# A change to a kernel

A Trainium2 kernel in Tile. Each change is traced through the code before it is run; then its result is given, and at the end why.

## The inputs

From the reference program:

~~~python
D_MODEL = 1024
BATCH = 1
SEQ = 1024
DEPTH = 1
EPS = 1e-6
POOL_WINDOWS = (2, 4, 8, 16)
N_POOL_GROUPS = len(POOL_WINDOWS)
POOL_WIDTH = D_MODEL // 2
POOL_GC = POOL_WIDTH // N_POOL_GROUPS
HEAD_DIM = 64
N_Q_HEADS = (D_MODEL // 2) // HEAD_DIM
N_KV_HEADS = 2
GROUP = N_Q_HEADS // N_KV_HEADS
ATTN_WIDTH = N_Q_HEADS * HEAD_DIM
KV_WIDTH = N_KV_HEADS * HEAD_DIM
WINDOW = 128
BLOCK = 128
NEG_INF = -1e30
ROPE_THETA = 500000.0
ROT_DIM = HEAD_DIM // 4
N_BRANCHES = 2
GATE_WIDTH = N_BRANCHES * D_MODEL
IN_SPLITS = (POOL_WIDTH, POOL_WIDTH + ATTN_WIDTH, POOL_WIDTH + ATTN_WIDTH + KV_WIDTH,
             POOL_WIDTH + ATTN_WIDTH + 2 * KV_WIDTH)
IN_WIDTH = POOL_WIDTH + ATTN_WIDTH + 2 * KV_WIDTH + GATE_WIDTH
D_FF = 4 * D_MODEL
kernel_name = "hybrid_pool_swa_sink_gated_block"
_drawn_inputs = setup_inputs
def setup_inputs(seed: int = 0) -> dict:
    key = jax.random.key(seed)
    ks = jax.random.split(key, 16)
    nrm = jax.random.normal
    f32 = jnp.float32
    def gain(k):
        return 1.0 + 0.1 * nrm(k, (DEPTH, D_MODEL), f32)
    return {
        "x": nrm(ks[0], (BATCH, SEQ, D_MODEL), f32),
        "g_mix_pre": gain(ks[1]),
        "w_in": nrm(ks[2], (DEPTH, D_MODEL, IN_WIDTH), f32) * D_MODEL ** -0.5,
        "b_in": 0.02 * nrm(ks[3], (DEPTH, IN_WIDTH), f32),
        "w_pool": nrm(ks[4], (DEPTH, N_POOL_GROUPS, POOL_GC, POOL_GC), f32) * POOL_GC ** -0.5,
        "pool_scale": 1.0 + 0.1 * nrm(ks[5], (DEPTH, POOL_WIDTH), f32),
        "attn_sinks": 0.5 * nrm(ks[6], (DEPTH, N_Q_HEADS), f32),
        "w_branch_pool": nrm(ks[7], (DEPTH, POOL_WIDTH, D_MODEL), f32) * POOL_WIDTH ** -0.5,
        "w_branch_attn": nrm(ks[8], (DEPTH, ATTN_WIDTH, D_MODEL), f32) * ATTN_WIDTH ** -0.5,
        "w_out": nrm(ks[9], (DEPTH, D_MODEL, D_MODEL), f32) * D_MODEL ** -0.5,
        "g_mix_post": gain(ks[10]),
        "g_mlp_pre": gain(ks[11]),
        "w_up": nrm(ks[12], (DEPTH, D_MODEL, D_FF), f32) * D_MODEL ** -0.5,
        "w_down": nrm(ks[13], (DEPTH, D_FF, D_MODEL), f32) * D_FF ** -0.5,
        "g_mlp_post": gain(ks[14]),
    }
def setup_inputs(seed=0):
    import zlib
    import numpy as np
    out = dict(_drawn_inputs(seed))
    spreads = {}
    factors = {'b_in': 3.3, 'attn_sinks': 8.0}
    for name, (base, spread) in spreads.items():
        noise = np.random.default_rng([zlib.crc32(name.encode()), seed]).standard_normal(out[name].shape)
        drawn = base * np.exp(spread * noise) if base else spread * noise
        out[name] = __import__('jax').numpy.asarray(drawn.astype(out[name].dtype))
    for name, factor in factors.items():
        out[name] = (out[name] * factor).astype(out[name].dtype)
    return out
~~~

## The kernel

This version passes the check below. Parts that the changes do not touch are left out, as marked.

~~~python
import numpy as np
from contextlib import ExitStack
import concourse.bass as bass
import concourse.tile as tile
from concourse import mybir
from concourse._compat import with_exitstack
F32 = mybir.dt.float32
F32R = mybir.dt.float32r
AF = mybir.ActivationFunctionType
ALU = mybir.AluOpType
AX = mybir.AxisListType
P = 128
S = 1024
D = 1024
NT = S // P
NK = D // P
EPS = 1e-6
NEG = -1e30
WINDOWS = (2, 4, 8, 16)
# ... lines 20 to 40 left out
def block_kernel(ctx: ExitStack, tc, xt, x, consts, vecs, sinks, b_qkv, g_post, g_mlp_post,
# ... lines 42 to 45 left out
    bcp = ctx.enter_context(tc.tile_pool(name="bcp", bufs=2))
# ... lines 47 to 51 left out
    z_dram, u_dram = (spill[i:j] for i, j in ((0, 16), (16, 20)))
    cnt = [0]
    def nm(s):
        cnt[0] += 1
        return f"{s}_{cnt[0]}"
# ... lines 57 to 60 left out
    yp_pool = tc.tile_pool(name="yy", bufs=4, side="right")
    yy = yp_pool.__enter__()
    ga_ = ctx.enter_context(tc.tile_pool(name="ga", bufs=6))
    ap_pool = tc.tile_pool(name="ap", bufs=1)
    ap_ = ap_pool.__enter__()
    def at(tag, bufs, shape, dt=F32):
        return ap_.tile([P] + shape, dt, tag=tag, name=nm(tag), bufs=bufs)
    def bank(tag, shape=None):
        return psum["pool"].tile([P] + (shape or [512]), F32, tag=tag, name=nm(tag), bufs=psum["bufs"][tag])
    def small(n=8, tag="sm"):
        return sp.tile([P, n], F32, tag=tag, name=nm(tag))
    def flat(t):
        return t.rearrange("p a b -> p (a b)")
    def f32(ap):
        return ap.bitcast(F32)
    def split(hi, lo, src, eng=dve, first=None):
        if first is None:
            act.copy(hi, src)
        else:
            first.tensor_copy(hi, src)
        eng.tensor_tensor(lo, src, f32(hi), ALU.subtract)
# ... lines 82 to 137 left out
    def bcast(src, n):
        t = bcp.tile([P, 1024], F32, tag="bc", name=nm("bc"))
        nc.sync.dma_start(t[:, :n], src.unsqueeze(0).broadcast_to([P, n]))
        return t
    xpool = tc.tile_pool(name="xp", bufs=16, side="right", reuse_waits="tile")
# ... lines 143 to 147 left out
    def mm_q(n, k, bq):
        for j, (xh, h) in enumerate(PASSES):
            pe.matmul(bq, xs_[k][n // 4][:, xh, n % 4 * P:(n % 4 + 1) * P], wq[k][:, h, :],
                      start=k == 0 and j == 0, stop=k == NK - 1 and j == 2)
    def bkv_of(n):
        return bkv[n // 2 * 2][:, n % 2, :] if n < 4 else bkv[n][:, 0, :]
    def mm_kv(n, k, joint=False):
        for j, (xh, h) in enumerate(PASSES):
            pe.matmul(bkv_of(n), xs_[k][n // 4][:, xh, n % 4 * P:(n % 4 + 1) * P],
                      wkv[k // 2][:, h, k % 2, :], start=k == 0 and j == 0 and not (joint and n % 2),
                      stop=k == NK - 1 and j == 2 and not (joint and n % 2 == 0))
    bq01 = bank("sc", [2, 512])
    bq = {0: bq01[:, 0, :], 1: bq01[:, 1, :], 2: bank("mm"), 3: bank("mm")}
    bkv = {0: bank("at", [2, 256]), 2: bank("at", [2, 256])}
    bz = bank("mm")
    for j in range(11):
        pe.matmul(bz, zeros[:, 0, :P], zeros[:, 0, :], start=j == 0, stop=j == 10)
    def token_square(n):
        t = at("s8", 3, [D])
        nc.sync.dma_start(t, x[n])
        act.activation(t, t, AF.Square, accum_out=ssq[:, n:n + 1])
    for k in range(NK):
        xs = at("s4", 4, [S])
        ws = stage([768]) if k else ws_first
        if k < 2:
            nc.sync.dma_start(xs[:, :512], xt[k][:, :512])
            if k:
                nc.sync.dma_start(ws, w_qkv[k])
            else:
                nc.sync.dma_start(vec, vecs)
                nc.sync.dma_start(ws[:, 512:], w_qkv[k][:, 512:])
            nc.sync.dma_start(xs[:, 512:], xt[k][:, 512:])
        else:
            nc.sync.dma_start(xs, xt[k])
            nc.sync.dma_start(ws, w_qkv[k])
        halves_ = [xp.tile([P, 2, 512], F32R, tag="x", name=nm("x")) for _ in range(2)]
        gk = vec[:, V_G + k:V_G + k + 1]
        q = wslot([2, 512]) if k < 6 else ga_.tile([P, 2, 512], F32R, tag="ga", name=nm("wq"))
        if k % 2 == 0:
            wkv.append(ga_.tile([P, 2, 2, 256], F32R, tag="ga", name=nm("wkv")))
        kv = wkv[-1]
        for th, t in enumerate(halves_):
            c = slice(th * 512, (th + 1) * 512)
            act.activation(t[:, 0, :], xs[:, c], AF.Identity, scale=gk)
            dve.scalar_tensor_tensor(t[:, 1, :], xs[:, c], gk, f32(t[:, 0, :]), ALU.mult, ALU.subtract)
            if th == 0:
                split(q[:, 0, :], q[:, 1, :], ws[:, :512])
                split(kv[:, 0, k % 2, :], kv[:, 1, k % 2, :], ws[:, 512:])
        if k >= 2:
            token_square(k - 2)
        xs_.append(halves_)
        wq.append(q)
# ... lines 200 to 209 left out
    khi = at("khi", 1, [S], F32R)
    klo = at("klo", 1, [S], F32R)
# ... lines 212 to 214 left out
    def pre_qkv(n):
        tf = yy.tile([P, 1024], F32, tag="y", name=nm("y")) if n in (2, 3) else at("qkv", 3, [1024])
# ... lines 217 to 229 left out
        eng.tensor_tensor(rot[:, :, 0, :], a[:, :, 0, :], b[:, :, 1, :], ALU.subtract)
        eng.tensor_tensor(rot[:, :, 1, :], a[:, :, 1, :], b[:, :, 0, :], ALU.add)
    vfs = {}
    def split_v(src, tag, bufs):
        t = at(tag, bufs, [2, 2, HD], F32R)
        split(t[:, :, 0, :], t[:, :, 1, :], src, pool, pool)
        return t.rearrange("p a l d -> p a (l d)")
    def post_qkv(n):
        tf = tfs.pop(n)
        t = tf[:, :768].rearrange("p (h d) -> p h d", d=HD)
        if n:
            bt, bk = bank("at"), bank("at")
        else:
            b = bank("sc", [2, 512])
# ... lines 244 to 247 left out
        qt = at("qt", 2, [2, 512], F32R)
        split(qt[:, 0, :], qt[:, 1, :], bt)
        ks = slice(n * P, (n + 1) * P)
        split(khi[:, ks], klo[:, ks], bk[:, :P])
        qts[n] = qt
        vf = at("vf", 3, [2, HD])
# ... lines 254 to 256 left out
        if n:
            dv = at("df", 1, [2, HD])
            pool.tensor_tensor(dv, vf, vfs.pop(n - 1), ALU.subtract)
# ... lines 260 to 264 left out
    def score(n, g):
# ... lines 266 to 268 left out
        if g == 0:
            scores[n] = at("s8", 3, [2, 4, P])
        s4 = scores[n][:, :, 2 * g:2 * g + 2, :]
        sb = bank("sc", [2, 2, 256])
# ... lines 273 to 282 left out
    def score_prev(n, g):
        s4, other = prev.pop((n, g))
# ... lines 285 to 298 left out
    def softmax_scale(n):
        s8, nmx, es, den = soft.pop(n)
# ... lines 301 to 304 left out
    def attend_t(n):
        s8 = scores.pop(n)
        pt = [at("s4", 4, [NH, P], F32R) for _ in range(2)]
        for kv in range(2):
            b = bank("at", [4, P])
            for m in range(4):
                pe.transpose(b[:, m], s8[:, kv, m], ident)
            split(*(t[:, 4 * kv:4 * kv + 4] for t in pt), b)
        probs[n] = pt, None
    def attend_own(n):
        if n:
            pt = probs[n][0]
            pc = [at("s4", 4, [NH, P], F32R) for _ in range(2)]
            for t, s in zip(pc, pt):
                dve.tensor_tensor(t, f32(s), own_t.unsqueeze(1).broadcast_to([P, NH, P]), ALU.mult)
            probs[n] = pt, pc
    def attend_v(n):
        pt, pc = probs.pop(n)
        yt = yy.tile([P, 2, 4, P], F32, tag="y", name=nm("yt"))
        terms = ((vs[n - 1], pt), (dvs[n], pc)) if n else ((vs[0], pt),)
        rows = y_dram[n // 4][:, :, n % 4 * P:(n % 4 + 1) * P]
        for kv in range(2):
            yb = bank("at", [4, P])
            mms = [(v, p) for v, pp in terms for p in pp]
            for j, (v, p) in enumerate(mms):
                pe.matmul(flat(yb), v[:, kv, :], flat(p[:, 4 * kv:4 * kv + 4]), start=j == 0, stop=j == len(mms) - 1)
# ... lines 331 to 335 left out
    rb = bcp.tile([P, 1024], F32, tag="bc", name="rb_all")
    def make_rb(th):
        b = bank("mm")
# ... lines 339 to 342 left out
    def load_w(src, shape):
        ws = stage(shape)
        nc.sync.dma_start(ws, src)
        hi, lo = wslot(shape), wslot(shape)
        split(hi, lo, ws)
        return hi, lo
# ... lines 349 to 357 left out
    OPERAND = {1: "B11", 2: "B21", 3: "B22", 4: "T4", 5: "T1", 6: "T2", 7: "T3"}
    class Pairs:
        def __init__(self, src, big, result, close_first, close0, close1):
# ... lines 361 to 363 left out
            self.raw, self.w, self.sums, self.f0, self.b1 = {}, {}, {}, {}, {}
        def sum_tile(self, p):
            return ga_.tile([P, 2, 4, P], F32, tag="ga", name=nm("ws"))
        def load(self, f, t=None):
            t = stage([NK, P]) if t is None else t
            nc.sync.dma_start(t, self.src[f])
            self.raw[f] = t
        def operand(self, p, i):
            r0, r1_ = self.raw[2 * p], self.raw.get(2 * p + 1)
            if i in (5, 6, 3):
                if p not in self.sums:
                    self.sums[p] = self.sum_tile(p)
                    dve.tensor_tensor(self.sums[p][:, 0], r1_[:, :4], r1_[:, 4:], ALU.add)
                src, s2 = self.sums[p][:, 0], self.sums[p][:, 1]
                if i == 6:
                    dve.tensor_tensor(s2, src, r0[:, :4], ALU.subtract)
                    src = s2
                elif i == 3:
                    src = r0[:, 4:]
                    dve.tensor_tensor(src, src, s2, ALU.subtract)
            elif i == 7:
                src = r0[:, :4]
                dve.tensor_tensor(src, r0[:, :4], r1_[:, :4], ALU.subtract)
            else:
                src = r0[:, :4] if i == 1 else r0[:, 4:] if i == 2 else r1_[:, 4:]
            t = self.big([2, 4, P]) if i in (5, 6, 7) and p else wslot([2, 4, P])
            split(t[:, 0], t[:, 1], src)
            self.w[p, i] = t
        def prepare(self, p):
            self.load(2 * p)
            self.operand(p, 1)
            self.operand(p, 2)
        def mm(self, b, p, i, kts=range(4), after=False):
            w, xo = self.w[p, i], self.X[OPERAND[i]]
            for kt in kts:
                for j, (wh, xh) in enumerate(PASSES):
                    pe.matmul(b, w[:, wh, kt, :], xo[kt][:, xh, :], start=not after and kt == 0 and j == 0,
                              stop=kt == 3 and j == 2, skip_group_check=after)
        def m1(self, p, b, f=None):
            self.b1[p] = b
            self.mm(b, p, 1)
            self.f0[p] = self.result() if f is None else f
            act.copy(self.f0[p][:, 512:], b)
        def m2(self, p):
# ... lines 408 to 419 stand in the diff
            if 7 not in done:
# ... lines 421 to 440 stand in the diff
        while todo:
            todo.pop(0)()
    def ar(shape):
        return ga_.tile([P] + shape, F32R, tag="ga", name=nm("ar"))
    def load_u(gi):
        ws = stage([NK, P])
        nc.sync.dma_start(ws, w_u[gi])
        def parts():
            wu[gi] = wslot([NK, P]), wslot([NK, P])
            split(*wu[gi], ws)
        between[1].append(parts)
    def load_wb(gi):
        ws = stage([D])
        nc.sync.dma_start(ws, w_bp[gi])
        def parts():
            hi, lo = wb[gi] = wslot([D]), wslot([D])
            sc = vec[:, V_PS + gi:V_PS + gi + 1]
            act.activation(hi, ws, AF.Identity, scale=sc)
            dve.scalar_tensor_tensor(lo, ws, sc, f32(hi), ALU.mult, ALU.subtract)
        between[0].append(parts)
    def u_half(gi, th):
        if th == 0:
            ut[gi] = ga_.tile([P, S], F32, tag="ga", name=nm("u"))
        (whi, wlo), u = wu[gi], ut[gi]
        sl = slice(th * 512, (th + 1) * 512)
        b = bank("mm")
        mms = [(k, xh, 0) for k in range(NK) for xh in range(2)] + [(k, 0, 1) for k in range(NK)]
        for j, (k, xh, h) in enumerate(mms):
            pe.matmul(b, (whi, wlo)[h][:, k, :], xr(k, xh, th), start=j == 0, stop=j == len(mms) - 1)
            if j == 7:
                if held[0]:
                    held.append(th)
                else:
                    flush(between[th])
            if j % 2:
                yield 2 * 0.227
        dve.tensor_tensor(u[:, sl], b, rb[:, sl], ALU.mult)
        if th == 1:
            nc.sync.dma_start(u_dram[gi], u)
    def wb_half(gi, dj):
        if dj == 0:
            wt[gi] = ga_.tile([P, D], F32, tag="ga", name=nm("wt"))
        (whi, wlo), t = wb[gi], wt[gi]
        sl = slice(dj * 512, (dj + 1) * 512)
        b = bank("mm")
        for j, (ph, w) in enumerate(((0, whi), (1, whi), (0, wlo))):
            pe.matmul(b, wpts[0][:, ph, gi, :], w[:, sl], start=j == 0, stop=j == 2)
        yield 3 * 0.227
        def out():
            act.copy(t[:, sl], b)
            if dj == 1:
                nc.sync.dma_start(wbp_dram[:, :, gi, :].rearrange("m c n -> c m n"),
                                  t.rearrange("c (m n) -> c m n", n=P))
        between[dj].append(out)
    ut, wt, wpts, held = {}, {}, [], [False]
    def others():
        for n in range(4, NT):
            flush(late)
            bq[n] = bank("mm")
            for k in range(NK):
                mm_q(n, k, bq[n])
                if n == NT - 1 and k == 3:
                    flush(between[1])
                yield 3 * 0.227
            if n == NT - 2:
                load_u(3)
            bkv[n] = bank("at" if n == 4 else "mm", [1, 256])
            for k in range(NK):
                mm_kv(n, k)
                yield 3 * 0.12
            if n == 4:
                late.append(lambda: pre_qkv(4))
            else:
                pre_qkv(n)
        wps = stage([4, P])
        nc.sync.dma_start(wps, w_pool)
        between[0].append(lambda: split(wpt[:, 0], wpt[:, 1], wps))
        wpt = bcp.tile([P, 2, 4, P], F32R, tag="bc", name="wpt")
        wpts.append(wpt)
        for gi in (3, 2, 1, 0):
            load_wb(gi)
            if gi:
                load_u(gi - 1)
            yield from u_half(gi, 0)
            if gi < 3:
                yield from wb_half(gi + 1, 1)
            yield from u_half(gi, 1)
            yield from wb_half(gi, 0)
        yield from wb_half(0, 1)
    def release():
        held[0] = False
        while len(held) > 1:
            flush(between[held.pop()])
    stream = others()
    owed = [0.0]
    def fill(t):
        owed[0] += t
        while owed[0] > 0:
            c = next(stream, None)
            if c is None:
# ... lines 541 to 550 stand in the diff
            t = place()
            pool.tensor_tensor(t[:, step:], src[:, step:], src[:, :S - step], ALU.add)
            pool.tensor_copy(t[:, :step], src[:, :step])
            src, step = t, 2 * step
        cn = cst[:, C_CNT:C_CNT + w]
        pool.tensor_tensor(src[:, w - 1:], src[:, w - 1:], cn[:, w - 1:].broadcast_to([P, S - w + 1]), ALU.mult)
# ... lines 557 to 562 stand in the diff
        act.activation(f, f, AF.Sigmoid, bias=vec[:, V_BG + m:V_BG + m + 1])
        nc.scalar.dma_start(z_dram[m], f)
    def gate_close0(m, f):
        dve.tensor_tensor(f[:, 512:], f[:, 512:], rb[:, 512:], ALU.mult)
        gate_close(m, f)
    def gate_close1(m, f):
        dve.tensor_tensor(f, f, rb, ALU.mult)
        gate_close(m, f)
    def gate_result():
        return flat(yy.tile([P, 2, 512], F32, tag="y", name=nm("z")))
    gt = Pairs(w_g, ar, gate_result, gate_first, gate_close0, gate_close1)
    raw_x = {}
    def load_x(kt, place):
        for k in (kt, 4 + kt):
            t = place()
            nc.sync.dma_start(t, xt[k])
            raw_x.setdefault(kt, []).append(t)
    def build_gate(kt, place):
        ab = raw_x.pop(kt)
        act.activation(ab[0], ab[0], AF.Identity, scale=vec[:, V_G + kt:V_G + kt + 1])
        gb = vec[:, V_G + 4 + kt:V_G + 5 + kt]
        a0, a1, b0, b1 = (t[:, th * 512:(th + 1) * 512] for t in ab for th in range(2))
        dve.tensor_tensor(a0, a1, a0, ALU.subtract)
        dve.scalar_tensor_tensor(a1, b1, gb, a1, ALU.mult, ALU.subtract)
        dve.scalar_tensor_tensor(b1, b1, gb, a0, ALU.mult, ALU.subtract)
        dve.scalar_tensor_tensor(b0, b0, gb, b1, ALU.mult, ALU.subtract)
        yield
        for name, src in (("T2", b1), ("T1", a0), ("T3", a1), ("T4", b0)):
            t = place()
            split(t[:, 0, :], t[:, 1, :], src)
            gt.X[name][kt] = t
        yield
    for kt in range(4):
        for n, (k, th) in (("B11", (kt, 0)), ("B21", (4 + kt, 0)), ("B22", (4 + kt, 1))):
            gt.X[n][kt] = xs_[k][th]
    LOW, HIGH = range(4), range(4, 8)
    with tc.manual_schedule(engines={mybir.EngineType.PE, mybir.EngineType.DVE, mybir.EngineType.Activation}):
        rsqrt(r1, ssq, NT)
        act.activation(warm, r1[:, :1], AF.Exp)
# ... lines 602 to 631 left out
        for n in range(NT):
# ... lines 633 to 656 left out
            if n == 6:
                load_x(0, lambda: at("qkv", 3, [S]))
            elif n == 7:
                gt.prepare(0)
# ... lines 661 to 664 left out
        gt.prepare(1)
        fill(1e3)
        flush(between[0])
        flush(between[1])
        gt.prepare(2)
        load_x(1, lambda: ga_.tile([P, S], F32, tag="ga", name=nm("xr")))
        for _ in build_gate(0, lambda: xp.tile([P, 2, 512], F32R, tag="x", name=nm("T"))):
            pass
# ... lines 673 to 676 left out
    psum["bufs"] = {"at": 4, "mm": 4}
    gp_pool = tc.tile_pool(name="gp", bufs=17, reuse_waits="tile")
    gp = gp_pool.__enter__()
    def g32(shape):
        return gp.tile([P] + shape, F32, tag="g", name=nm("g"))
    def gr(shape):
        return gp.tile([P] + shape, F32R, tag="g", name=nm("gr"))
    NG0, NHELD = 8, 6
    def first(p):
        gt.m1(p, bank("mm"), g32([S]) if 2 <= p < NHELD else None)
    def second(p):
        gt.m2(p)
        if p >= NHELD:
            nc.scalar.dma_start(z_dram[2 * p], gt.f0.pop(p))
    def later_builds():
        for kt in (1, 2, 3):
            yield from build_gate(kt, lambda: gr([2, 512]))
    with tc.manual_schedule(engines={mybir.EngineType.PE, mybir.EngineType.DVE, mybir.EngineType.Activation,
                                     mybir.EngineType.SP}):
        builds = later_builds()
        gt.load(6)
        gt.load(8)
        load_x(2, lambda: g32([S]))
        first(0)
        first(1)
        for p in range(NG0):
            if p + 3 < NG0:
                gt.operand(p + 3, 1)
            if p + 2 < NG0:
                first(p + 2)
            if p == 6:
                gt.operand(0, 7)
            if 1 <= p <= 6:
                next(builds)
            if p == 5:
                gt.operand(0, 6)
            second(p)
            if p + 3 < NG0:
                gt.operand(p + 3, 2)
            if p == 1:
                load_x(3, lambda: ga_.tile([P, S], F32, tag="ga", name=nm("xr")))
            if p + 5 < NG0:
                gt.load(2 * p + 10)
            elif p < 5:
                gt.load(p - 3)
            elif p == 6:
                gt.load(2)
                gt.load(3, g32([NK, P]))
    def x32(shape):
# ... lines 726 to 771 stand in the diff
            for kt in range(2):
                for j, (wh, xh) in enumerate(PASSES):
                    pe.matmul(b, w[wh][:, kt, :], xo[xh][:, kt, :], start=not after and kt == 0 and j == 0,
                              stop=kt == 1 and j == 2, skip_group_check=after)
# ... lines 776 to 782 stand in the diff
            self.mm(x, p, 1)
            act.copy(t[:, 0], x)
            b = self.bank(p)
# ... lines 786 to 834 stand in the diff
            nc.sync.dma_start(t, z_dram[base + 2 * j:base + 2 * j + 2, :, th * 512:(th + 1) * 512]
                              .rearrange("m p n -> p m n"))
    def branch(w, rhs, base, m):
        if m % 2 == 0:
            gate_pair(base, m // 2)
        z = zg[base, m // 2]
        whi, wlo = load_w(w, [4, P])
        bs = [bank("mm"), bank("mm")]
# ... lines 843 to 863 stand in the diff
        for t in ts if behind else ():
            pool.tensor_copy(t[:, 0, :1], behind[:, 0, :1])
        for j, t in enumerate(ts):
            nc.sync.dma_start(t, W_Q[quad][2 * j:2 * j + 2].rearrange("k p n -> p k n"))
        return ts
    def wo_add(ts, quad):
        for j, t in enumerate(ts):
            pool.dma_start(t, W_Q[quad][2 * j:2 * j + 2].rearrange("k p n -> p k n"), accum_op=ALU.add)
    def a32(shape):
# ... lines 873 to 889 stand in the diff
    def merged(kh, th):
        return [zg[8, 2 * kh + j][th] for j in range(2)]
    b11, b12 = merged(0, 1), merged(0, 0)
    for m in range(8):
        branch(wbp_dram[m], lambda k, hl, th: ysp[k][hl][:, th * 512:(th + 1) * 512], 0, m)
        if m == 4:
            s3 = wo_load((1, 0), bc32, zg[0, 2][1])
            wo_add(s3, (0, 0))
        if m % 2:
            merge(m // 2)
        if m == 0:
            wop[1] = split_pairs(wo_load((0, 0), stage), x_place)
        elif m == 2:
            wop[5] = split_pairs(sums, x_place, zg[0, 1][1])
            wo_add(sums, (0, 0))
        elif m in (4, 6):
            j = m // 2 - 2
            gop.setdefault(1, []).extend(split_pairs(b11[j:j + 1], gr))
            dve.tensor_tensor(b11[j], b11[j], b12[j], ALU.subtract)
    gop[5] = split_pairs(b11, ar)
    xpool.__exit__(None, None, None)
    xqpool = tc.tile_pool(name="xq", bufs=4, side="right", reuse_waits="tile")
    xq = xqpool.__enter__()
    opool = tc.tile_pool(name="wo", bufs=12, side="right", reuse_waits="tile")
    wo = opool.__enter__()
    def o_place(shape):
        return wo.tile([P] + shape, F32R, tag="wo", name=nm("wo"))
    def xq_tile(shape, dt=F32R, name="x1"):
        return xq.tile([P] + shape, dt, tag="x1", name=nm(name))
    def yy_tile(shape, dt=F32R, name="x1"):
        return yy.tile([P] + shape, dt, tag="y", name=nm(name))
    def mean_sq(src_halves, junk_halves):
        a = small(2, "sq")
        for i in range(2):
            act.activation(junk_halves[i], src_halves[i], AF.Square, scale=ROOT_D, accum_out=a[:, i:i + 1])
        b = small()[:, :1]
        dve.tensor_scalar(b, a[:, 0:1], EPS, None, ALU.add)
        r = small(1, "rr")
        rsqrt_sum(r, a[:, 1:2], b)
# ... lines 929 to 932 left out
    def wo_mm(i, bs, after=False, blocks=()):
        for t in range(4):
            for kt in range(4):
                for j, (gh, wh) in enumerate(PASSES):
                    pe.matmul(bs[t], gop[i][kt // 2][gh][:, kt % 2, t * P:(t + 1) * P], wop[i][kt // 2][wh][:, kt % 2],
                              start=not after and kt == 0 and j == 0, stop=kt == 3 and j == 2, skip_group_check=after)
# ... lines 939 to 941 left out
    def out_post(n, second):
        t = hs[n]
        src = t[:, :512], second
# ... lines 945 to 947 left out
        for dj in range(2):
            sl = slice(dj * 512, (dj + 1) * 512)
            dve.scalar_tensor_tensor(t[:, sl], src[dj], r, gpost_b[:, sl], ALU.mult, ALU.mult)
# ... lines 951 to 965 left out
    def split_gain(t, src, k):
        act.activation(t[:, 0, :], src, AF.Identity, scale=gain(k))
        dve.scalar_tensor_tensor(t[:, 1, :], src, gain(k), f32(t[:, 0, :]), ALU.mult, ALU.subtract)
    raw = [None] * 4
    def tr_block(th, k, tag="at"):
        b = bank(tag, [4, P])
        for i in range(4):
            pe.transpose(b[:, i, :], hs[4 * th + i][:, k * P:(k + 1) * P], ident)
        return flat(b)
    def build_first(kt, h):
        if h == 0:
            raw[kt] = ga_.tile([P, 2, 512], F32, tag="ga", name=nm("raw"))
        k = 4 * h + kt
        b = tr_block(0, k, "at" if h else "mm")
        t = gr([2, 512])
        split_gain(t, b, k)
        act.activation(raw[kt][:, h, :], b, AF.Identity, scale=gain(k))
        X["B21" if h else "B11"][kt] = t
    def build_second(kt):
        b12, b22 = tr_block(1, kt), tr_block(1, 4 + kt)
        tmp = g32([2, 512])
        r11, r21 = raw[kt][:, 0, :], raw[kt][:, 1, :]
        t3, t2 = tmp[:, 0, :], tmp[:, 1, :]
        act.activation(t3, b12, AF.Identity, scale=gain(kt))
        dve.scalar_tensor_tensor(r11, b12, gain(kt), r11, ALU.mult, ALU.subtract)
        dve.scalar_tensor_tensor(t2, b22, gain(4 + kt), r11, ALU.mult, ALU.subtract)
        dve.scalar_tensor_tensor(t3, b22, gain(4 + kt), t3, ALU.mult, ALU.subtract)
        t = ar([2, 512])
        split_gain(t, b22, 4 + kt)
        X["B22"][kt] = t
        second_parts(kt, (("T2", t2), ("T3", t3)))
        dve.tensor_tensor(r21, r21, t2, ALU.subtract)
    def second_parts(kt, parts):
        for name, src in parts:
            t = (xq_tile([2, 512], name=name) if kt == 0 else
                 fp.tile([P, 2, 512], F32R, tag="T", name=nm(name)))
            split(t[:, 0, :], t[:, 1, :], src)
            X[name][kt] = t
    def build_third(kt):
        second_parts(kt, (("T1", raw[kt][:, 0, :]), ("T4", raw[kt][:, 1, :])))
# ... lines 1006 to 1008 left out
    def up_close0(m, f):
        act.activation(f[:, 512:], f[:, 512:], AF.Relu)
        act.activation(f, f, AF.Square)
        def store():
            g = f_odd.pop(m + 1)
            t = g32([2, 512])
            s4 = bcp.tile([P, 1024], F32, tag="bc", name=nm("s4"))[:, :512]
            dve.tensor_tensor(t[:, 0, :], f[:, 512:], g[:, 512:], ALU.add)
            dve.tensor_tensor(t[:, 1, :], t[:, 0, :], f[:, :512], ALU.subtract)
            dve.tensor_tensor(f[:, 512:], f[:, :512], f[:, 512:], ALU.subtract)
            dve.tensor_tensor(s4, g[:, :512], t[:, 1, :], ALU.subtract)
# ... lines 1020 to 1024 left out
        stores.append(store)
    stores = []
    def flush():
        while stores:
            stores.pop()()
# ... lines 1030 to 1034 left out
    def up_big(shape):
        return yy_tile(shape, name="wx")
    class UpPairs(Pairs):
        def sum_tile(self, p):
            return bcp.tile([P, 2, 4, P], F32, tag="bc", name="ws_first") if p == 0 else super().sum_tile(p)
    up = UpPairs(w_up, up_big, lambda: g32([S]), up_close_first, up_close0, up_close1)
    X = up.X
    X4, Y4 = [bank("at") for _ in range(4)], [bank("mm") for _ in range(4)]
    b21, b22 = merged(1, 1), merged(1, 0)
# ... lines 1044 to 1047 left out
    for p_, q_ in zip(b11, b22):
        dve.scalar_tensor_tensor(p_, p_, -1.0, q_, ALU.mult, ALU.subtract)
    gop[6] = split_pairs(b11, gr)
    wop[6] = split_pairs(sums, wslot)
    wo_add(sums, (0, 1))
# ... lines 1053 to 1056 left out
    for p_, q_ in zip(b12, b22):
        dve.tensor_tensor(p_, q_, p_, ALU.subtract)
    gop[7] = split_pairs(b12, gr)
    wop[7] = split_pairs(s3, o_place)
    gpost_b = bcast(g_post, D)
    act.activation(gpost_b[:, 512:], gpost_b[:, 512:], AF.Identity, scale=-1.0)
    junk_o = bcp.tile([P, 1024], F32, tag="bc", name="junk_o")[:, :512]
    for t in wo_mm(6, X4, True):
        act.copy(hs[t][:, :512], X4[t])
    gop[3] = split_pairs(b22, o_place)
    wop[3] = split_pairs(sums, o_place)
    for t in wo_mm(7, X4, True):
        dve.tensor_tensor(hs[t][:, 512:], hs[t][:, 512:], X4[t], ALU.add)
    gop[2] = split_pairs(b21, ar)
    wop[2] = split_pairs(wo_load((0, 1), stage), gr)
    for p_, q_ in zip(b11, b21):
        dve.scalar_tensor_tensor(p_, p_, -1.0, q_, ALU.mult, ALU.subtract)
    gop[4] = split_pairs(b11, gr)
    wop[4] = split_pairs(wo_load((1, 1), stage), gr)
# ... lines 1076 to 1080 left out
    Y4 = [bank("mm") for _ in range(4)]
    p2 = wo_mm(2, Y4, False, {(3, 0): (1, 0), (3, 2): (2, 0)})
    p4 = wo_mm(4, X4, True, {(2, 2): (0, 0), (3, 0): (3, 0)})
    for t in p2:
        dve.tensor_tensor(hs[4 + t][:, :512], hs[4 + t][:, :512], Y4[t], ALU.add)
        next(p4)
# ... lines 1087 to 1091 left out
    fpool = tc.tile_pool(name="fp", bufs=12, side="right", reuse_waits="tile")
# ... lines 1093 to 1096 left out
    B_OF = {"B11": (0, 0), "B12": (0, 1), "B21": (1, 0), "B22": (1, 1)}
    NS = NF // 4
# ... lines 1099 to 1106 left out
    for p in range(3, NF0):
        up.load(2 * p, fp.tile([P, NK, P], F32, tag="T", name=nm("wr")))
    for p in (3, 4):
        for i in (1, 2):
            up.operand(p, i)
    up.load(0)
    up.load(1)
    def first_kt(kt):
        up.mm(b6, 0, 6, (kt,))
        up.mm(b7, 0, 7, (kt,))
    for p in range(4):
        up.m1(p, bank("mm"))
# ... lines 1119 to 1123 left out
    up.m1(4, bank("mm"))
    up.operand(5, 1)
    up.operand(5, 2)
    build_second(1)
    up.operand(0, 6)
    up.m1(5, bank("mm"))
    up.m2(2)
    up.operand(6, 1)
    up.operand(6, 2)
    up.operand(0, 7)
# ... lines 1134 to 1136 left out
    up.m1(6, bank("mm"))
    b6, b7 = bank("at"), bank("at")
# ... lines 1139 to 1146 left out
    for i in (5, 4, 3):
        up.operand(0, i)
# ... lines 1149 to 1151 left out
    def load_pair(p):
        up.load(2 * p)
        up.load(2 * p + 1, g32([NK, P]))
    load_pair(1)
    up.rest(0, bcp.tile([P, S], F32, tag="bc", name="f1_first"), b6, b7, bank("at"), done=(6, 7),
            b4=bank("mm"))
    for p in range(1, NP):
        first = p < NF0
        for i in (6, 7, 5, 4, 3) if first else (1, 6, 2, 7, 5, 4, 3):
            up.operand(p, i)
        tag = "at" if p % 2 == 0 else "mm"
        if p == NP - 1:
            for s_, (ft, wt) in ((0, (stage([2, 512]), stage([2, 512]))), (1, (stage([2, 512]), g32([2, 512]))),
                                 (2, (g32([2, 512]), g32([2, 512])))):
                nc.sync.dma_start(ft, f_block(A_OF[1], s_))
                nc.sync.dma_start(wt, w_block("B11", s_))
                early_raw[s_] = ft, wt
            fo = wslot([2, 512]), wslot([2, 512])
            split(*fo, early_raw[0][0])
            wo_ = gr([2, 512]), gr([2, 512])
            split(*wo_, early_raw[0][1])
# ... lines 1173 to 1177 left out
        elif p == 4 + NT:
            close_eps()
        if not first:
            up.m1(p, bank(tag))
# ... lines 1182 to 1189 left out
    rpool = tc.tile_pool(name="rp", bufs=24, side="right", reuse_waits="tile")
# ... lines 1191 to 1195 left out
        return dl.tile([P, 2, 512], F32, tag="raw", name=nm("raw"), bufs=4)
# ... lines 1197 to 1230 left out
                dve.tensor_tensor(wt, res["B22", s_], wt, ALU.subtract)
            elif i == 7:
                wt = res["B12", s_]
                dve.tensor_tensor(wt, res["B22", s_], wt, ALU.subtract)
            else:
                wt = streamed("B21", s_)
                dve.tensor_tensor(wt, wt, res["B11", s_], ALU.subtract)
# ... lines 1238 to 1267 left out
    PRODUCTS = (1, 5, 6, 3, 7, 2, 4)
    LATE = 3
    steps = [(i, s_) for i in PRODUCTS for s_ in range(NS)]
# ... lines 1271 to 1369 left out
def kernel(**inputs):
# ... lines 1371 to 1374 left out
    for name, arr in _layout(inputs):
        arrays[f"in_{name}_dram"] = np.ascontiguousarray(arr)
        args.append(nc.dram_tensor(f"in_{name}_dram", arr.shape, F32, kind="ExternalInput").ap())
    x1 = nc.dram_tensor("x1_dram", (NT, P, D), F32, kind="Internal").ap()
    spill = nc.dram_tensor("spill_dram", (20, P, S), F32, kind="Internal").ap()
# ... lines 1380 to 1387 left out
~~~

## The check

Each version is built for the chip and then run in the instruction-level simulator with its race detector on. The run must end, and the outputs must be finite and agree with the reference within bounds. A version can fail by a data race, a semaphore race, a deadlock, NaN or inf, wrong values, a read of memory that it has not written, or a refusal by the build. The simulator fills memory that was never written with NaN and refuses most reads of bytes that still belong to an earlier tile. Tile gives a tile its slot at its first write; tiles of one tag take their slots in the order in which the code first writes them, while other ready work may be reordered; a deadlock over slots is found when the kernel is built.

## Change 1, to the kernel above

~~~diff
--- before.py
+++ after.py
@@ -408,12 +408,13 @@
             b = self.b1.pop(p)
             self.mm(b, p, 2, after=True)
             self.close_first(self.f0[p][:, :512], b)
-        def rest(self, p, f1, b6, b7, b5, done=(), then=None, b4=None):
+        def rest(self, p, f1, b6, b7, b5, done=(), side=lambda: None, b4=None):
             f0 = self.f0.pop(p)
             u2 = f0[:, 512:]
             if 6 not in done:
                 self.mm(b6, p, 6)
             dve.tensor_tensor(u2, u2, b6, ALU.add)
+            side()
             if p in self.b1:
                 self.f0[p] = f0
                 self.m2(p)
@@ -421,20 +422,22 @@
                 self.mm(b7, p, 7)
             v7 = f1[:, 512:] if b4 is None else f1[:, :512]
             dve.tensor_tensor(v7, u2, b7, ALU.add)
-            if then:
-                then()
+            side()
             self.mm(b5, p, 5)
             dve.tensor_tensor(f1[:, 512:], v7, b5, ALU.add)
+            side()
             if b4 is None:
                 self.mm(b7, p, 4, after=True)
                 dve.tensor_tensor(f1[:, :512], u2, b7, ALU.add)
             else:
                 self.mm(b4, p, 4)
                 dve.tensor_tensor(v7, v7, b4, ALU.add)
+            side()
+            self.mm(b5, p, 3, after=True)
             self.close1(2 * p + 1, f1)
-            self.mm(b5, p, 3, after=True)
             dve.tensor_tensor(u2, u2, b5, ALU.add)
             self.close0(2 * p, f0)
+            side()
     wu, wb = {}, {}
     late, between = [], ([], [])
     def flush(todo):
@@ -541,10 +544,11 @@
                 owed[0] = 0.0
                 return
             owed[0] -= c
-    def pool_diff(gi, place):
-        w = WINDOWS[gi]
-        u = place()
-        nc.sync.dma_start(u, u_dram[gi])
+    def diff_load(gi, place):
+        diffs[gi] = place()
+        nc.sync.dma_start(diffs[gi], u_dram[gi])
+    def diff_sums(gi, place):
+        w, u = WINDOWS[gi], diffs.pop(gi)
         act.activation(u, u, AF.Identity, bias=vec[:, V_BU + gi:V_BU + gi + 1])
         src, step = u, 1
         while step < w:
@@ -557,6 +561,7 @@
         pool.tensor_tensor(src[:, :w - 1], src[:, :w - 1], cn[:, :w - 1], ALU.mult)
         pool.tensor_tensor(u, src, u, ALU.subtract)
         pool.dma_start(u_dram[gi], u)
+    diffs = {}
     def gate_first(f, b):
         dve.tensor_tensor(f, b, rb[:, :512], ALU.mult)
     def gate_close(m, f):
@@ -726,46 +731,52 @@
         return xp.tile([P] + shape, F32, tag="x", name=nm("q"))
     def x_place(shape):
         return xp.tile([P] + shape, F32R, tag="x", name=nm("wo"))
+    def b32(shape):
+        return bcp.tile([P] + shape, F32, tag="bc", name=nm("ws"))
     class Halves:
         PRODUCT = {1: ("A11", "B11"), 2: ("A12", "B21"), 3: ("S4", "B22"), 4: ("A22", "T4"),
                    5: ("S1", "T1"), 6: ("S2", "T2"), 7: ("S3", "T3")}
         def __init__(self, w, quad, base):
             self.w, self.quad, self.base = w, quad, base
-            self.raw, self.ops, self.wops, self.tmp, self.x = {}, {}, {}, {}, {}
+            self.raw, self.ops, self.wraw, self.wops, self.tmp, self.x = {}, {}, {}, {}, {}, {}
         def load(self, place):
-            for q in ((0, 0), (1, 0), (0, 1), (1, 1)):
+            for q in ((0, 0), (0, 1), (1, 0), (1, 1)):
                 self.raw[q] = place([2, 512])
                 nc.sync.dma_start(self.raw[q], self.quad(*q))
-        def split(self, name, src, place):
+        def split(self, name, place):
+            q = {"B11": (0, 0), "B21": (1, 0), "B22": (1, 1), "T1": (0, 0), "T2": (1, 1), "T3": (0, 1),
+                 "T4": (1, 0)}[name]
             self.ops[name] = place([2, 512]), place([2, 512])
-            split(*self.ops[name], src)
-        def split_raw(self, name, place):
-            self.split(name, self.raw[int(name[1]) - 1, int(name[2]) - 1], place)
-        def sums(self):
+            split(*self.ops[name], self.raw[q])
+        def sums(self, part):
             b11, b12, b21, b22 = (self.raw[q] for q in ((0, 0), (0, 1), (1, 0), (1, 1)))
-            pool.tensor_tensor(b11, b12, b11, ALU.subtract)
-            pool.tensor_tensor(b12, b22, b12, ALU.subtract)
-            pool.tensor_tensor(b22, b22, b11, ALU.subtract)
-            pool.tensor_tensor(b21, b21, b22, ALU.subtract)
-        def split_sums(self, place):
-            for name, q in (("T1", (0, 0)), ("T2", (1, 1)), ("T3", (0, 1)), ("T4", (1, 0))):
-                self.split(name, self.raw.pop(q), place)
-        def weights(self, p):
+            if part == 0:
+                pool.tensor_tensor(b11, b12, b11, ALU.subtract)
+                pool.tensor_tensor(b12, b22, b12, ALU.subtract)
+            else:
+                pool.tensor_tensor(b22, b22, b11, ALU.subtract)
+                pool.tensor_tensor(b21, b21, b22, ALU.subtract)
+        def load_w(self, p):
             r = stage([2, 4, P])
             nc.sync.dma_start(r, self.w[2 * p:2 * p + 2].rearrange("m p k n -> p m k n"))
+            self.wraw[p] = r
+        def weights(self, p):
+            r = self.wraw.pop(p)
             a11, a12, a21, a22 = (r[:, m, 2 * k:2 * k + 2] for m in range(2) for k in range(2))
-            t = yy.tile([P, 4, 2, P], F32, tag="y", name=nm("ws"))
+            t = b32([4, 2, P])
             pool.tensor_tensor(t[:, 0], a21, a22, ALU.add)
+            pool.tensor_tensor(a21, a11, a21, ALU.subtract)
             pool.tensor_tensor(t[:, 1], t[:, 0], a11, ALU.subtract)
             pool.tensor_tensor(t[:, 2], a12, t[:, 1], ALU.subtract)
-            pool.tensor_tensor(a21, a11, a21, ALU.subtract)
             rh, rl = wslot([4, 2, P]), wslot([4, 2, P])
-            split(rh, rl, r.rearrange("p m (h k) n -> p (m h) k n", h=2))
             sh, sl = ar([3, 2, P]), ar([3, 2, P])
-            split(sh, sl, t[:, :3], pool)
+            def splits():
+                split(rh, rl, r.rearrange("p m (h k) n -> p (m h) k n", h=2))
+                split(sh, sl, t[:, :3], pool)
             self.wops[p] = {n: (h[:, i], l[:, i]) for n, h, l, i in (
                 ("A11", rh, rl, 0), ("A12", rh, rl, 1), ("S3", rh, rl, 2), ("A22", rh, rl, 3),
                 ("S1", sh, sl, 0), ("S2", sh, sl, 1), ("S4", sh, sl, 2))}
+            return splits
         def mm(self, b, p, i, after=False):
             wn, xn = self.PRODUCT[i]
             w, xo = self.wops[p][wn], self.ops[xn]
@@ -776,7 +787,6 @@
         def bank(self, p):
             return bank("at" if p % 2 == 0 else "mm")
         def first(self, p):
-            gate_pair(self.base, p)
             z = zg[self.base, p]
             x, t = self.bank(p), g32([2, 512])
             self.x[p], self.tmp[p] = x, t
@@ -786,49 +796,28 @@
             self.mm(b, p, 2)
             dve.tensor_tensor(t[:, 1], t[:, 0], b, ALU.add)
             dve.tensor_tensor(z[0][:, 0], z[0][:, 0], t[:, 1], ALU.mult)
-        def rest(self, p, between):
+        def rest(self, p, sides, between):
             z, x, t, t2 = zg[self.base, p], self.x.pop(p), self.tmp.pop(p), g32([2, 512])
             y = self.bank(p)
             self.mm(y, p, 5)
             act.copy(t2[:, 0], y)
+            sides[0]()
             self.mm(x, p, 6, True)
             act.copy(t[:, 0], x)
+            sides[1]()
             self.mm(y, p, 3, True)
             dve.tensor_tensor(t[:, 0], t[:, 0], y, ALU.add)
             dve.tensor_tensor(z[1][:, 0], z[1][:, 0], t[:, 0], ALU.mult)
+            sides[2]()
             self.mm(x, p, 7, True)
             dve.tensor_tensor(t2[:, 0], t2[:, 0], x, ALU.add)
+            dve.tensor_tensor(z[1][:, 1], z[1][:, 1], t2[:, 0], ALU.mult)
+            sides[3]()
             between()
             self.mm(x, p, 4, True)
-            dve.tensor_tensor(z[1][:, 1], z[1][:, 1], t2[:, 0], ALU.mult)
             dve.tensor_tensor(z[0][:, 1], z[0][:, 1], x, ALU.mult)
     ba = Halves(w_ba, lambda kh, th: y_dram[th][:, 2 * kh:2 * kh + 2], 8)
-    def build_attn():
-        ba.split_raw("B22", gr)
-        ba.sums()
-        ba.split_sums(x_place)
-        ba.weights(1)
-    for p in range(8):
-        if NHELD <= p + 1 < 8:
-            gt.f0[p + 1] = gate_result()
-            nc.sync.dma_start(gt.f0[p + 1], z_dram[2 * p + 2])
-        if p > 1:
-            gt.load(2 * p)
-            gt.load(2 * p + 1, g32([NK, P]) if p > 2 else None)
-        for i in (6, 7, 5, 4, 3) if p else (5, 4, 3):
-            gt.operand(p, i)
-        if p < 4:
-            pool_diff(3 - p, lambda: flat(x32([2, 512])))
-        elif p == 5:
-            ba.load(x32)
-            ba.split_raw("B11", x_place)
-            ba.split_raw("B21", x_place)
-        elif p == 6:
-            ba.weights(0)
-        tag = "at" if p % 2 == 0 else "mm"
-        gt.rest(p, gate_result(), bank(tag), bank(tag), bank(tag), then=build_attn if p == 7 else None,
-                b4=None if p else bank("mm"))
-    zg = {}
+    zg, ysp, dif = {}, {}, {}
     def gate_pair(base, j):
         zg[base, j] = [g32([2, 512]) for _ in range(2)]
         for th, t in enumerate(zg[base, j]):
@@ -843,21 +832,14 @@
         mm_fm(bs, whi, wlo, rhs, 4)
         for th in range(2):
             dve.tensor_tensor(z[th][:, m % 2], z[th][:, m % 2], bs[th], ALU.mult)
-    def pool_part(gi):
-        u = yy.tile([P, S], F32, tag="y", name=nm("d"))
-        nc.sync.dma_start(u, u_dram[gi])
+    def pool_load(gi):
+        dif[gi] = yy.tile([P, S], F32, tag="y", name=nm("d"))
+        nc.sync.dma_start(dif[gi], u_dram[gi])
+    def pool_split(gi):
         hi = xp.tile([P, S], F32R, tag="x", name=nm("yphi"))
         lo = xp.tile([P, S], F32R, tag="x", name=nm("yplo"))
-        split(hi, lo, u)
+        split(hi, lo, dif.pop(gi))
         ysp[gi] = hi, lo
-    gop, wop = {}, {}
-    def split_pairs(srcs, place, behind=None):
-        ops = [(place([2, 512]), place([2, 512])) for _ in srcs]
-        for hi, _ in ops if behind else ():
-            pool.tensor_copy(hi[:, 0, :1], behind[:, 0, :1])
-        for (hi, lo), t in zip(ops, srcs):
-            split(hi, lo, t)
-        return ops
     W_Q = {(a, b): w_o[4 * b:4 * b + 4, :, 512 * a:512 * a + 512] for a in range(2) for b in range(2)}
     def wo_load(quad, place, behind=None):
         ts = [place([2, 512]) for _ in range(2)]
@@ -873,17 +855,83 @@
         return ga_.tile([P] + shape, F32, tag="ga", name=nm("s1"))
     def bc32(shape):
         return bcp.tile([P] + shape, F32, tag="bc", name=nm("s3"))
-    ysp = {}
-    ba.first(0)
-    for p in range(4):
-        if p < 2:
-            ba.weights(p + 2)
-        ba.rest(p, (lambda: ba.first(p + 1)) if p < 3 else (lambda: None))
-        if p == 2:
-            sums = wo_load((1, 0), a32, zg[8, 2][1])
-            wo_add(sums, (1, 1))
-        for gi in ((), (0,), (1,), (2, 3))[p]:
-            pool_part(gi)
+    def xq32():
+        return flat(x32([2, 512]))
+    def nothing():
+        pass
+    PAIR = (6, 7, 5, 4, 3)
+    with tc.manual_schedule(engines={mybir.EngineType.PE, mybir.EngineType.DVE, mybir.EngineType.Activation,
+                                     mybir.EngineType.SP, mybir.EngineType.Pool}):
+        extra = {(0, 3): lambda: diff_sums(3, xq32), (1, 2): lambda: diff_sums(2, xq32),
+                 (2, 2): lambda: diff_sums(1, xq32), (3, 2): lambda: diff_sums(0, xq32),
+                 (5, 1): lambda: ba.split("B11", x_place), (5, 2): lambda: ba.sums(0),
+                 (5, 3): lambda: ba.split("B21", x_place), (6, 1): lambda: ba.split("B22", gr),
+                 (6, 2): lambda: ba.sums(1), (6, 3): lambda: w_todo.append(ba.weights(0)),
+                 (7, 0): lambda: w_todo.pop()(),
+                 (7, 1): lambda: ba.split("T1", gr), (7, 2): lambda: ba.split("T2", x_place),
+                 (7, 3): lambda: (ba.split("T3", x_place), w_todo.append(ba.weights(1)))}
+        w_todo = []
+        for i in (5, 4, 3):
+            gt.operand(0, i)
+        for p in range(8):
+            if NHELD <= p + 1 < 8:
+                gt.f0[p + 1] = gate_result()
+                nc.sync.dma_start(gt.f0[p + 1], z_dram[2 * p + 2])
+            if p + 2 < 8:
+                gt.load(2 * p + 4)
+                gt.load(2 * p + 5, g32([NK, P]))
+            if p < 4:
+                diff_load(3 - p, xq32)
+            elif p == 4:
+                ba.load(x32)
+            elif p == 6:
+                ba.load_w(0)
+            elif p == 7:
+                ba.load_w(1)
+                gate_pair(8, 0)
+            order, steps = iter(PAIR), iter(range(9))
+            def side():
+                k = next(steps)
+                if p < 7:
+                    i = next(order, None)
+                    if i:
+                        gt.operand(p + 1, i)
+                extra.get((p, k), nothing)()
+            tag = "at" if p % 2 == 0 else "mm"
+            gt.rest(p, gate_result(), bank(tag), bank(tag), bank(tag), side=side, b4=None if p else bank("mm"))
+        ba.load_w(2)
+        ba.first(0)
+        w_todo.pop()()
+        ba.split("T4", x_place)
+        gate_pair(8, 1)
+        ba.first(1)
+        def w_next(p):
+            if p + 2 < 4:
+                w_todo.append(ba.weights(p + 2))
+        def w_split(p):
+            if w_todo:
+                w_todo.pop()()
+        for p in range(4):
+            if p < 1:
+                ba.load_w(p + 3)
+            if p < 2:
+                gate_pair(8, p + 2)
+            pool_load(p)
+            if p == 2:
+                sums = wo_load((1, 0), a32)
+            elif p == 3:
+                wo_add(sums, (1, 1))
+            ba.rest(p, (nothing if p < 0 else lambda: w_next(p), nothing, lambda: w_split(p),
+                        lambda: pool_split(p)),
+                    (lambda: ba.first(p + 2)) if p < 2 else nothing)
+    gop, wop = {}, {}
+    def split_pairs(srcs, place, behind=None):
+        ops = [(place([2, 512]), place([2, 512])) for _ in srcs]
+        for hi, _ in ops if behind else ():
+            pool.tensor_copy(hi[:, 0, :1], behind[:, 0, :1])
+        for (hi, lo), t in zip(ops, srcs):
+            split(hi, lo, t)
+        return ops
     def merge(j):
         for z, zp in zip(zg[8, j], zg.pop((0, j))):
             dve.tensor_tensor(z, z, zp, ALU.add)
~~~

### Trace

1. Hunks in order.
 - `rest`: `then` becomes `side`, called five times (after the 6-, 7-, 5- and 4-product adds, and at the end). `mm(b5, p, 3)` moves ahead of `close1`.
 - `pool_diff` splits into `diff_load` (SP DMA from `u_dram`) and `diff_sums` (Act bias, Pool adds), joined by the dict `diffs`.
 - `Halves`: `split` takes its source from a name table, `sums` has two parts, `load_w` is split from `weights` (scratch now in `bc`, splits returned as a closure), and `rest` takes four `sides`.
 - The old gate loop goes. `pool_part` becomes `pool_load` and `pool_split`. `split_pairs`, `gop`, `wop` move down.
 - A new loop under `manual_schedule` on PE, DVE, Activation, SP and Pool runs `gt.rest` with operands of pair p+1 in its sides, then the attention branch.

2. `rest`. Side numbers by hand: 0 after the 6-product, 1 after 7, 2 after 5, 3 after 4, 4 at the end. Does moving `mm(b5, p, 3, after=True)` ahead of `close1` hurt? The matmul adds to `b5` after `dve.tensor_tensor(f1[:, 512:], v7, b5, ALU.add)` read it, and `close1` handles `f1`, `f0` then being finished by the next add into `u2`. The b5 accesses keep their order, so the partial sum in that bank stays intact. Callers with `side` unset get the no-op lambda; a caller in left-out lines cannot be judged.

3. Operand order for pair p+1: `PAIR = (6, 7, 5, 4, 3)`, one per side. i=6 builds `sums` from r1 and r0 before i=7 overwrites `r0[:, :4]`. i=5 reads `sums[:, 0]`, i=4 reads `r1_[:, 4:]`, and i=3 reads `r0[:, 4:]` and `s2`. Values match the former order. Pair 0 gets 6 and 7 in the earlier phase and 5, 4, 3 before the loop. The last reader of `raw[2(p+1)+1]` is thus i=4, at side 3 of trip p.

4. Closures: `side` reads `p` when called, inside the same trip, and so do the lambdas of the attention loop. `w_todo` is assigned before any call. `steps` yields up to nine values and five are taken. No name is unset there.

5. Space in tag `g`: `bufs=17`, not changed. Which tiles live at loop entry? `first(p)` puts `f0[2]` to `f0[5]` in `g32`: 4. `later_builds` puts T1 to T4 of kt 1, 2, 3 in `gr`: 12, read by products 4 to 7 of every pair, so live to p = 7. `gt.load(3, g32([NK, P]))`: 1. The two `load_x(2)` tiles died in the kt = 2 build. That is 4 + 12 + 1 = 17: the pool is full. `f0[0]`, `f0[1]` are `gate_result()` tiles in `yy`, so rest(0) and rest(1) return no `g` slot; `ar` operands are in `ga`.

6. Trip p = 0. SP order: `gt.load(4)` (stage), `gt.load(5, g32)`, `diff_load(3)`. load(5) needs a `g` slot and the only one to come back is raw[3]'s, after operand(1, 4) at side 3. The extra is `(0, 3)`: in `side`, `gt.operand(p + 1, i)` comes before `extra.get(...)`. So Act issues the hi copy of operand(1, 4) first, DVE the lo, raw[3] is released, load(5) and then `diff_load(3)` go out, and the Act bias in `diff_sums(3)` gets its data. This trip runs through. The stage buffer count is in left-out lines and is not needed here.

7. Trip p = 1. SP order: `gt.load(6)`, `gt.load(7, g32)`, `diff_load(2)`. Live in `g`: f0[2..5], 12 T tiles, raw[5]: 17 again. load(7) waits for a slot. Does anything release one before raw[5]? f0[2] goes only with rest(2), T tiles later still. So load(7) waits for raw[5], whose last reader is operand(2, 4) at side 3.

8. Is something needed before side 3 that stands behind load(7)? `(1, 2): lambda: diff_sums(2, xq32)` runs at side 2. Its first instruction, `act.activation(u, u, AF.Identity, bias=...)`, reads the tile that `diff_load(2)` fills. That DMA is issued by SP after load(7), and `manual_schedule` names SP, so SP stands at load(7) and never reaches `diff_load(2)`.

9. Following the ring: Act bias of `diff_sums(2)` → `diff_load(2)` → load(7) in SP order → release of raw[5] → the hi copy of operand(2, 4) through `split`, `act.copy(hi, src)`, which stands after the bias on Activation. Could either queue step around it? SP and Activation are both named in `manual_schedule`, so code order holds on both, and the ScalarE queue is strict FIFO as well. The ring closes on every schedule.

10. Trip p = 2 repeats the shape: load(9) needs raw[7]'s slot (side 3) or f0[2] (end of rest(2)), while `(2, 2)` wants `diff_load(1)`. From p = 3 f0[2]'s slot is free, so `(3, 2)` is harmless.

11. Remaining places, briefly. `sums(0)` and `sums(1)`: B11 is split at (5, 1) before `sums(0)` overwrites it at (5, 2); B21 at (5, 3) and B22 at (6, 1) are split before `sums(1)` at (6, 2). The T table maps T1→(0,0), T2→(1,1), T3→(0,1), T4→(1,0), as before. `weights`: moving `a21 = a11 - a21` up is after `a21 + a22` was taken, and neither later sum reads a21. Pool operands there are SBUF tiles, so the rule against GpSimd touching PSUM is kept. `z[1][:, 1]` is multiplied before `between`, after its t2 sum.

12. Weighing: arithmetic and names hold where printed. The first fault met is the slot ring of trip p = 1, certain from the printed pool size and orders, repeated in trip 2. The forecast is a deadlock, most likely reported while the build assigns slots.

Verdict before the run: it deadlocks (chance of passing: 8 in 100).

### Result

The version deadlocked.

~~~text
DeadlockException: Deadlock detected!
Tile g_406_2465 (needed by I-2466, InstDMACopy from kernel.py::369) is waiting for a slot of tag 'g' of pool 'gp' (bufs=17); all of that tag's slots are held by g_340_2030, g_345_2066, g_352_2111, g_361_2159, g_388_2346, gr_353_2125, gr_354_2128, gr_355_2131, gr_356_2134, gr_367_2214, gr_368_2217, gr_369_2220, gr_370_2223, gr_378_2287, gr_379_2290, gr_380_2293, gr_381_2296.
If the tiles on a line above must be live at the same time, raise bufs= for their tag or give some of them another tag.
  line 1432, in kernel: with tile.TileContext(nc) as tc:
~~~

## Trying a fix

Steps 7 to 9 found this ring: `g_406` is trip 1's `gt.load(7)`; `g_388` is raw[5]; the other four `g` tiles are f0[2..5], the twelve `gr` the T tiles. The repair must issue `diff_load` ahead of the blocked load; this also mends trip 2.

~~~diff
--- before.py
+++ after.py
@@ -878,10 +878,10 @@
                 gt.f0[p + 1] = gate_result()
                 nc.sync.dma_start(gt.f0[p + 1], z_dram[2 * p + 2])
+            if p < 4:
+                diff_load(3 - p, xq32)
             if p + 2 < 8:
                 gt.load(2 * p + 4)
                 gt.load(2 * p + 5, g32([NK, P]))
-            if p < 4:
-                diff_load(3 - p, xq32)
-            elif p == 4:
+            if p == 4:
                 ba.load(x32)
             elif p == 6:
~~~

With `diff_load` first, the bias at side 2 no longer depends on `load(7)` or `load(9)`; each waits only for side 3, and its data is first wanted a trip later. The `x` tag should have eight free slots against five tiles of `diff_sums(3)` plus the next load. In trip 7, T2 and T3 free six `g` slots before the T1 split. Left-out stage and `wslot` counts could hide another ring, so a pass is likely, not certain. Chance of passing: 77 in 100.

The patched version passed the check.

The pass confirms that issuing `diff_load` first opens the ring, and no further deadlock, race or wrong value showed; the patched version was not run on a chip. The patch cures the fault for the check: every load, tile and operand order of the change stays, and only the SP order within trips 0 to 3 moves. Trip 2 passed in the same run, not alone. The forecast left the stage and `wslot` counts open, since their lines are left out. The word "must" before the patch is too strict: running `diff_sums` at side 3 in trips 1 and 2, after `gt.operand(p + 1, 4)` as trip 0 does, would open this ring too; that was not run.

## Why change 1 failed

A tile waits for its slot at its first write, as stated under the check; that code order holds on a manually scheduled engine is taken from the name `manual_schedule`, and the message and the pass of the patch, which moves only SP's order, agree with it. A DMA waiting for a slot thus holds back every later SP DMA. Before the change, the loop lay outside `manual_schedule` as printed, and from trip 2 on it loaded pair p in trip p, when the earlier raw tile was already used.

On a chip. The build stops while the instructions are being ordered, so no program exists and nothing reaches a chip.

The trace in hindsight. The forecast before the first run was right. Steps 5 to 9 decided it: the sum in step 5 and the ring in step 9 agree with the message. Step 10's repeat in trip 2, where load(9) wants raw[7]'s slot, was never reached by the failing build; the patched version does not have it, since `diff_load(1)` goes out before load(9). Step 2's left-out callers and step 6's left-out stage count did not bear on the result; the pass shows that they held in the patched version.

To carry over. When loads are moved earlier under `manual_schedule`, count the tag's live tiles, then check whether the reader that frees the awaited slot stands behind work that needs a later DMA on the same queue.
